# A change to a kernel

A Trainium2 kernel in raw Bass. Each change is traced through the code before it is run; then its result is given, and at the end why.

## The inputs

From the reference program:

~~~python
D_MODEL = 1024
BATCH = 1
SEQ = 1024
DEPTH = 1
N_ATTN_HEADS = 8
HEAD_DIM = 64
ATTN_WIDTH = N_ATTN_HEADS * HEAD_DIM
CONV_GROUPS = 8
CONV_WIDTH = 512
CONV_K = 3
D_FF = 4 * D_MODEL
PLE_DIM = 256
Q_BLOCK = 128
EPS = 1e-6
SPLIT_SIZES = (ATTN_WIDTH, ATTN_WIDTH, ATTN_WIDTH, CONV_WIDTH, CONV_WIDTH, CONV_WIDTH, D_MODEL, D_MODEL)
SPLIT_POINTS = tuple(int(v) for v in np.cumsum(SPLIT_SIZES)[:-1])
D_IN = sum(SPLIT_SIZES)
DEPTH_2 = 2
N_MEM = 256
BLOCK_Q = 128
MIX_WIDTH = D_MODEL
MEM_WIDTH = D_MODEL // 4
MAIN_WIDTH = MIX_WIDTH - MEM_WIDTH
MEM_HEADS = 4
MEM_DIM = MEM_WIDTH // MEM_HEADS
MLA_V = 64
MLA_HEADS = MAIN_WIDTH // MLA_V
MLA_NOPE = 64
MLA_ROPE = 32
MLA_QK = MLA_NOPE + MLA_ROPE
Q_LORA = 384
KV_LORA = 256
ROPE_THETA = 10000.0
MAX_POS_OFFSET = 4096
FOX_DIM = 64
FOX_HEADS = MAIN_WIDTH // FOX_DIM
N_A = (DEPTH_2 + 1) // 2
N_B = DEPTH_2 // 2
A_IN = Q_LORA + KV_LORA + MLA_ROPE + MEM_WIDTH + MIX_WIDTH
_drawn_inputs = setup_inputs
def setup_inputs(seed=0):
    out = dict(first_inputs(seed))
    for name, value in second_inputs(seed + 1).items():
        if name != "x":
            out[name + "_2"] = value
    return out
def setup_inputs(seed=0):
    import zlib
    import numpy as np
    out = dict(_drawn_inputs(seed))
    spreads = {}
    factors = {'g_ple': 8.0,
     'norm_pre_2': 5.145,
     'norm_post_2': 7.744,
     'mem_norm_2': 8.0,
     'q_norm_a_2': 8.0,
     'kv_norm_a_2': 8.0}
    for name, (base, spread) in spreads.items():
        noise = np.random.default_rng([zlib.crc32(name.encode()), seed]).standard_normal(out[name].shape)
        drawn = base * np.exp(spread * noise) if base else spread * noise
        out[name] = __import__('jax').numpy.asarray(drawn.astype(out[name].dtype))
    for name, factor in factors.items():
        out[name] = (out[name] * factor).astype(out[name].dtype)
    return out
~~~

## The kernel

This version passes the check below. Parts that the changes do not touch are left out, as marked.

~~~python
from contextlib import ExitStack
import numpy as np
import concourse.bass as bass
from concourse import mybir
F32 = mybir.dt.float32
F32R = mybir.dt.float32r
I32 = mybir.dt.int32
ALU = mybir.AluOpType
ACT = mybir.ActivationFunctionType
AX = mybir.AxisListType
P = 128
S = 1024
D = 1024
KT = D // P
HALF = 512
N_MEM = 256
EPS = 1e-6
SB_PAIRS = 4
# ... lines 19 to 22 left out
FOX_PAIRS = 6
MAIN_TILES = 6
# ... lines 25 to 29 left out
C_ID, C_ONE, C_TRI, C_REST = 0, 128, 256, 384
C_MASK01, C_CAP, C_NEG = 512, 768, 1024
# ... lines 32 to 34 left out
N_CONST = 1554
# ... lines 36 to 47 left out
class Tally:
    def __init__(self):
        self.counts = {}
    def now(self, what):
        return self.counts.get(what if isinstance(what, str) else id(what), 0)
    def take(self, what, k=1):
        before = self.now(what)
        self.counts[what if isinstance(what, str) else id(what)] = before + k
# ... lines 56 to 62 stand in the diff
    def sem(name):
        return ctx.enter_context(nc.semaphore(name))
    con = sb("con", [P, N_CONST], F32)
    vec = sb("vec", [P, N_VEC], F32)
    tri_r = sb("tri_r", [P, P], F32R)
    rest_r = sb("rest_r", [P, P], F32R)
    id_r = sb("id_r", [P, P], F32R)
    neg_r = sb("neg_r", [P, 2, 256], F32R)
    zero_r = sb("zero_r", [P, P], F32R)
    neg_flat = neg_r[:, :, :].rearrange("p a b -> p (a b)")
# ... lines 73 to 81 left out
    hh = sb("hh", [P, KT, S], F32R)
    hl = sb("hl", [P, KT, S], F32R)
# ... lines 84 to 87 left out
    def at(unit, name, shape, dt, extra=0):
        with ExitStack() as s:
            if unit or extra:
                s.enter_context(nc.sbuf_tensor(name + "_below", [P, unit * UNIT // 4 + extra // 4], F32))
            t = s.enter_context(nc.sbuf_tensor(name, shape, dt))
        return t
    assert region + UNITS * UNIT <= nc.sbuf_usable_end, (region, nc.sbuf_usable_end)
    gate_t = z_t
    ident, ones = con[:, C_ID:C_ID + P], con[:, C_ONE:C_ONE + P]
    x_t = at(0, "x_t", [P, KT, S], F32)
    y_t = at(8, "y_t", [P, KT, S], F32)
# ... lines 99 to 114 stand in the diff
    cv = at(19, "cv", [P, S], F32)
    mix_t = at(16, "mix_t", [P, KT, S], F32)
# ... lines 117 to 126 left out
    km_h = [at(18 + 2 * i, f"km_h{i}", [P, 2, N_MEM], F32R) for i in range(2)]
    km_l = [at(18 + 2 * i, f"km_l{i}", [P, 2, N_MEM], F32R, 2048) for i in range(2)]
# ... lines 129 to 143 left out
    trig = at(18, "trig", [P, S], F32)
# ... lines 145 to 156 stand in the diff
    ps = ctx.enter_context(nc.psum_tensor("ps", [P, 2, S], F32))
    aux = ctx.enter_context(nc.psum_tensor("aux", [P, 2, HALF], F32))
    ob = ctx.enter_context(nc.psum_tensor("ob", [P, 2, HALF], F32))
    init_in, x_in, p_in, m_in, pos_in, xold_in = map(sem, ("init_in", "x_in", "p_in", "m_in", "pos_in", "xold_in"))
    raw_in, out_in = [sem(f"raw_in{i}") for i in range(2)], [sem(f"out_in{i}") for i in range(4)]
    ot_out, spill_done, end_out = map(sem, ("ot_out", "spill_done", "end_out"))
    w_high, w_split, slab_begun, work_done = map(sem, ("w_high", "w_split", "slab_begun", "work_done"))
    work_free = [sem(f"work_free{i}") for i in range(2)]
    act_end, dve_end, act_chain, dve_chain = map(sem, ("act_end", "dve_end", "act_chain", "dve_chain"))
    const_ready = sem("const_ready")
    high_ready, tile_ready, tile_split = map(sem, ("high_ready", "tile_ready", "tile_split"))
    sq_ready, sq_used, rt_ready, diag_ready = map(sem, ("sq_ready", "sq_used", "rt_ready", "diag_ready"))
    nt_ready, nh_ready, norm_ready = map(sem, ("nt_ready", "nh_ready", "norm_ready"))
    upd_ready, final_ready = map(sem, ("upd_ready", "final_ready"))
# ... lines 171 to 176 stand in the diff
    ahead_ready, fox_ready = map(sem, ("ahead_ready", "fox_ready"))
    gate_out, gate_in = [sem(f"gate_out{i}") for i in range(2)], sem("gate_in")
    block = ctx.enter_context(nc.Block())
    def barrier(eng, t, me):
        eng.drain().then_inc(me, 1)
        n = t.next("end")
# ... lines 183 to 193 stand in the diff
        for n in range(4 * heads + 1):
            h, c = divmod(n, 4)
# ... lines 196 to 199 left out
    MEMORY = ({(1, 0): "q"}, 2)
    LATENT = ({(0, 0): "q", (0, 1): "kv", (0, 2): "vt"}, 1)
    FOX = ({(0, 0): "q", (0, 1): "k", (1, 0): "v", (1, 1): "vt"}, 2)
# ... lines 203 to 205 left out
    def _(sp):
# ... lines 207 to 242 left out
    def _(pe):
        t = Tally()
        def work():
            w = t.take("work")
            if w >= 2:
                pe.wait_ge(work_free[w % 2], w // 2)
            return w, w % 2
        def evacuated(w):
            pe.wait_ge(work_free[w % 2], w // 2 + 1)
# ... lines 252 to 256 left out
        def proj(w, sl, ks, rh, rl, n=S, ready=None):
# ... lines 258 to 269 left out
        def product(ks, rh, rl, n=S, ready=None, sl=None):
            sl = slab() if sl is None else sl
            w, slot = work()
            proj(slot, sl, ks, rh, rl, n, ready)
            return w
        def transposes(src, n):
            w, slot = work()
            for j in range(n):
                m = pe.transpose(ps[:, slot, j * P:(j + 1) * P], src[:, j * P:(j + 1) * P], ident)
            m.then_inc(work_done, 1)
            return w
        def norm_stats(ktiles, n):
# ... lines 282 to 291 left out
            m.then_inc(work_done, 1)
# ... lines 293 to 295 left out
        pe.wait_ge(init_in, 32)
# ... lines 297 to 361 stand in the diff
        for m in range(KT):
# ... lines 363 to 369 stand in the diff
        def from_split(ktiles):
            base = t.take(tile_split, ktiles)
            return lambda i: pe.wait_ge(tile_split, base + i + 1)
        ready = from_split(KT)
# ... lines 374 to 377 left out
        ready = norm_tiles(KT)
# ... lines 379 to 394 left out
        ready = from_split(2)
# ... lines 396 to 404 left out
        ready = norm_tiles(KT)
        for layer in range(2):
# ... lines 407 to 414 left out
        ready = norm_tiles(KT)
        def attend(heads, pieces, project, q_of, k_of, v_of, rows, keys_of, causal, bias=None):
# ... lines 417 to 482 left out
                    project(piece, following)
# ... lines 484 to 490 stand in the diff
            for m in range(KT):
                product(range(KT), hh, hl)
# ... lines 493 to 498 left out
        for _ in range(5):
# ... lines 500 to 516 left out
        for piece in ("q", "kv", "vt"):
# ... lines 518 to 523 left out
        ready = norm_tiles(KT)
        memory_attention(1, ready)
        product(range(KT), hh, hl)
        def fox_piece(piece, pair):
# ... lines 528 to 530 left out
            else:
# ... lines 532 to 538 stand in the diff
        output()
        assert t.now("slab") == TOTAL_SLABS, (t.now("slab"), TOTAL_SLABS)
    vcol = lambda c, rows=slice(0, P): vec[rows, c:c + 1]
    ccol = lambda c, rows=slice(0, P): con[rows, c:c + 1]
    LO, HI = slice(0, 64), slice(64, P)
    @block.scalar
    def _(act):
        t = Tally()
        def work():
            w = t.take("work")
            act.wait_ge(work_done, w + 1)
            return w, w % 2
        def skip(n=1):
            t.take("work", n)
        def evacuated(w):
            act.wait_ge(work_free[w % 2], w // 2 + 1)
        def chain(ins):
            ins.then_inc(act_chain, 1)
            act.wait_ge(act_chain, t.next(act_chain))
        def copy(out_, in_, scale=1.0):
            return act.activation(out_, in_, ACT.Copy, scale=scale)
        def take_out(dst, func=ACT.Copy, n=S, **kw):
            w, slot = work()
            act.activation(dst, ps[:, slot, 0:n], func, **kw).then_inc(work_free[slot], 1)
            return w
        def norm_stats(src, ktiles, n, d, ready=None):
# ... lines 565 to 572 left out
            act.activation(rt[:, 0:n // P], ps[:, slot, 0:n // P], ACT.Sqrt, bias=ccol(C_EPS), scale=1.0 / d).then_inc(rt_ready, 1)
            skip()
        def norm_tiles(ktiles, n, dst):
            for k in range(ktiles):
                act.wait_ge(nt_ready, t.next(nt_ready))
                copy(dst[:, k, :], nt[k % 2][:, 0:n]).then_inc(nh_ready, 1)
# ... lines 579 to 585 stand in the diff
        act.wait_ge(init_in, 32)
        act.wait_ge(x_in, 16 * KT)
# ... lines 588 to 635 stand in the diff
            w = t.take("work")
            evacuated(w)
            copy(c_h[:, j, :], cv[:, :]).then_inc(high_ready, 1)
# ... lines 639 to 695 left out
        for layer in range(2):
# ... lines 697 to 706 left out
        def attend(heads, pieces, project, keys_of, tile_of):
            def turned():
                g = t.take("pt")
                act.wait_ge(pt_done, g + 1)
                copy(pt_h[g % 2][:, :], aux[:, g % 2, :]).then_inc(pth_ready, 1)
            for now, before, piece, following in attention_steps(heads, pieces):
                groups = keys_of(before % 4) // 256 if before is not None else 0
                for i in range(2):
                    if i < groups:
                        turned()
                    if now is not None:
                        keys = keys_of(now % 4)
                        w = t.take("work")
                        j = (2 * now + i) % 4
                        act.wait_ge(nm_ready, t.next(nm_ready))
                        act.activation(prob[now % 2][i][:, 0:keys], ps[:, w % 2, 0:keys], ACT.Exp, bias=nm[:, j:j + 1],
                                       scale=1.0, accum_out=rsum[:, j:j + 1]).then_inc(work_free[w % 2], 1)
                for _ in range(2, groups):
                    turned()
                if before is not None:
                    h, c = divmod(before, 4)
                    rows = (LO, HI)[h % 2]
                    o = t.take("oa")
                    act.wait_ge(oa_done, o + 1)
                    if c == 0 and h % 2 == 0:
                        if t.now(ot_out) > 0:
                            act.wait_ge(ot_out, t.now(ot_out))
                    copy(ot[rows, c * 256:(c + 1) * 256], ob[0:64, o % 2, 0:256]).then_inc(oa_taken, 1)
                    if c == 3 and h % 2 == 1:
                        act.wait_ge(oa_taken, t.now("oa"))
                        act.dma_start(spill_out[tile_of(h // 2)], ot[:, :]).then_inc(ot_out, 16)
                        t.take(ot_out, 16)
# ... lines 739 to 746 stand in the diff
                    act.wait_ge(gate_out[m % 2], 16 * (m // 2))
                w = take_out(gt[m % 2][:, :], ACT.Silu)
                evacuated(w)
                act.dma_start(spill_gate[m], gt[m % 2][:, :]).then_inc(gate_out[m % 2], 16)
# ... lines 751 to 822 left out
        for piece in ("q", "kv", "vt"):
# ... lines 824 to 826 left out
        ready = updated()
# ... lines 828 to 833 left out
        w, slot = work()
        act.preload_act_table_set("natural_log_exp_and_others")
        act.activation(fx[:, :], ps[:, slot, :], ACT.Identity, bias=vcol(V_BF)).then_inc(work_free[slot], 1)
        evacuated(w)
        chain(act.activation(fe[:, :], fx[:, :], ACT.Abs))
        chain(act.activation(fe[:, :], fe[:, :], ACT.Exp, scale=-1.0))
# ... lines 840 to 846 stand in the diff
            elif piece == "v":
                take_out(fvt[:, :])
            else:
                w, slot = work()
                copy(vf[pair % 2][0][:, :, :], ps[:, slot, :].rearrange("p (k f) -> p k f", k=8)).then_inc(high_ready, 1)
        act.wait_ge(fox_ready, 1)
        for piece in ("q", "k", "v", "vt"):
# ... lines 854 to 857 left out
    def _(dve):
        t = Tally()
        def work():
            w = t.take("work")
            dve.wait_ge(work_done, w + 1)
            return w, w % 2
        def skip(n=1):
            t.take("work", n)
        def evacuated(w):
            dve.wait_ge(work_free[w % 2], w // 2 + 1)
# ... lines 868 to 870 left out
        def chain(ins):
            dve.wait_ge(dve_chain, link(ins))
        def low(dst, src, hi):
            return dve.tensor_tensor(dst, src, hi.bitcast(F32), ALU.subtract)
        def low_out(dst, hi, slot_src, slot):
            dve.wait_ge(high_ready, t.next(high_ready))
            low(dst, slot_src, hi).then_inc(work_free[slot], 1)
# ... lines 878 to 909 left out
        def update(ysrc, xsrc, dst, gain, ready=upd_ready):
            w, slot = norm_stats(KT, S)
            before = None
            for k in range(KT + 1):
                if k < KT:
                    now = link(dve.scalar_tensor_tensor(out=ysrc[:, k, :], in0=ysrc[:, k, :], scalar=vcol(gain + k),
                                                        in1=ps[:, slot, :], op0=ALU.mult, op1=ALU.mult))
                if k > 0:
                    dve.wait_ge(dve_chain, before)
                    dve.tensor_tensor(dst[:, k - 1, :], xsrc[:, k - 1, :], ysrc[:, k - 1, :], ALU.add).then_inc(ready, 1)
                before = now
            dve.drain().then_inc(work_free[slot], 1)
        def zero_pads(pads):
            for q in pads:
# ... lines 924 to 930 stand in the diff
                i = dve.scalar_tensor_tensor(out=q_low[rows, h, :], in0=ps[rows, slot, :], scalar=SCALE_64,
                                             in1=q_high[rows, h, :].bitcast(F32), op0=ALU.mult, op1=ALU.subtract)
            i.then_inc(work_free[slot], 1)
        dve.wait_ge(init_in, 32)
        for dst, c in ((tri_r, C_TRI), (rest_r, C_REST), (id_r, C_ID)):
# ... lines 936 to 1001 stand in the diff
            w2, slot = work()
            evacuated(w)
            dve.tensor_tensor(cu[:, 2:2 + S], ps[:, slot, :], cc[:, :], ALU.mult).then_inc(work_free[slot], 1)
# ... lines 1005 to 1068 left out
        for layer in range(2):
# ... lines 1070 to 1079 left out
        def attend(heads, pieces, project, keys_of, forget=False):
# ... lines 1081 to 1101 left out
            for now, before, piece, following in attention_steps(heads, pieces):
# ... lines 1103 to 1114 left out
                    if i + 2 < groups:
                        turned()
# ... lines 1117 to 1124 stand in the diff
            if not gates_here:
                dve.wait_ge(gate_in, 16)
# ... lines 1127 to 1140 left out
        def rope(slot, dst):
            chain(dve.tensor_tensor(dst[64:96, :], ps[64:96, slot, :], trig[64:96, :], ALU.mult))
# ... lines 1143 to 1149 stand in the diff
        a0, a1, a2 = (a[HI, :] for a in ang)
        chain(dve.tensor_copy(a0, posi[HI, :]))
# ... lines 1152 to 1157 left out
        c1 = 6.28125
# ... lines 1159 to 1167 left out
        w, slot = work()
# ... lines 1169 to 1192 left out
        for piece in ("q", "kv", "vt"):
            latent_piece(piece, 0)
        attend(MLA_HEADS, LATENT, latent_piece, lambda c: (c + 1) * 256)
# ... lines 1196 to 1206 stand in the diff
        chain(dve.tensor_copy(a_base[0:32, :], b_all[0:32, :].bitcast(F32)))
# ... lines 1208 to 1220 stand in the diff
            elif piece == "v":
                skip()
# ... lines 1223 to 1226 left out
        for piece in ("q", "k", "v", "vt"):
# ... lines 1228 to 1236 left out
    for at, a, b in cols:
# ... lines 1238 to 1243 left out
    for pair in range(SB_PAIRS):
# ... lines 1245 to 1261 left out
    for layer in range(2):
# ... lines 1263 to 1274 left out
    for pair in range(FOX_PAIRS):
# ... lines 1276 to 1281 left out
    for at, g in gains:
# ... lines 1283 to 1291 left out
    before = i[:, None] < i[None, :]
# ... lines 1293 to 1311 left out
def kernel(**inputs):
# ... lines 1313 to 1315 left out
    arrays = {
# ... lines 1317 to 1327 left out
        "pos": np.ascontiguousarray(a["positions_2"][0]),
    }
# ... lines 1330 to 1335 stand in the diff
    program(nc, *args)
    r = run_bass_kernel_spmd(nc, [arrays], core_ids=[0])
    return np.ascontiguousarray(r.results[0]["out_t"].T)[None]
~~~

## The check

Each version is built for the chip and then run in the instruction-level simulator with its race detector on. The run must end, and the outputs must be finite and agree with the reference within bounds. A version can fail by a data race, a semaphore race, a deadlock, NaN or inf, wrong values, a read of memory that it has not written, or a refusal by the build. The simulator fills memory that was never written with NaN and refuses most reads of bytes that still belong to an earlier tile.

## Change 1, to the kernel above

~~~diff
--- before.py
+++ after.py
@@ -56,7 +56,7 @@
         return before
     def next(self, what, k=1):
         return self.take(what, k) + k
-def program(nc, wall, vecs, consts, xt, pt, memt, pos, spill_x, spill_out, spill_gate, out):
+def program(nc, wall, vecs, consts, xt, pt, memt, pos, spill_x, spill_o, spill_out, spill_gate, out):
     ctx = ExitStack()
     def sb(name, shape, dt):
         return ctx.enter_context(nc.sbuf_tensor(name, shape, dt))
@@ -99,16 +99,20 @@
     sq = [at(22 + i, f"sq{i}", [P, S], F32) for i in range(2)]
     nt = [at(24 + i, f"nt{i}", [P, S], F32) for i in range(2)]
     acc = at(26, "acc", [P, S], F32)
-    o_h, o_l = at(0, "o_h", [P, 4, S], F32R), at(4, "o_l", [P, 4, S], F32R)
-    qp_h, qp_l = at(8, "qp_h", [P, 2, S], F32R), at(10, "qp_l", [P, 2, S], F32R)
-    k_h, k_l = at(12, "k_h", [P, S], F32R), at(13, "k_l", [P, S], F32R)
-    vp_h, vp_l = at(14, "vp_h", [P, 2, 8, P], F32R), at(16, "vp_l", [P, 2, 8, P], F32R)
-    zb = [at(18 + i, f"zb{i}", [P, 2, HALF], F32) for i in range(2)]
-    eb = at(20, "eb", [P, 2, HALF], F32)
-    vt = at(20, "vt", [P, S], F32)
-    sp_h = [at(21 + i, f"sp_h{i}", [P, 2, HALF], F32R) for i in range(2)]
-    sp_l = [at(23 + i, f"sp_l{i}", [P, 2, HALF], F32R) for i in range(2)]
-    pw_h, pw_l = at(25, "pw_h", [P, 2, HALF], F32R), at(26, "pw_l", [P, 2, HALF], F32R)
+    pads = [(at(8 + 4 * i, f"qp_h{i}", [P, 2, S], F32R), at(10 + 4 * i, f"qp_l{i}", [P, 2, S], F32R)) for i in range(2)]
+    ks = [(at(2 + 2 * i, f"k_h{i}", [P, S], F32R), at(3 + 2 * i, f"k_l{i}", [P, S], F32R)) for i in range(2)]
+    vs = [(at(u, f"v_h{u}", [P, 8, P], F32R), at(u + 1, f"v_l{u}", [P, 8, P], F32R)) for u in (6, 16)]
+    vts = [at(u, f"vt{u}", [P, S], F32) for u in (6, 16)]
+    op = at(0, "op", [P, 2, S], F32R)
+    op_h, op_l = op[:, 0, :], op[:, 1, :]
+    zb = [at(18 + i, f"zb{i}", [P, 2, HALF], F32) for i in range(3)]
+    pw_l = [at(18 + i, f"pw_l{i}", [P, 2, HALF], F32R) for i in range(3)]
+    eb = [at(21 + i, f"eb{i}", [P, 2, HALF], F32) for i in range(3)]
+    sp_l = [at(21 + i, f"sp_l{i}", [P, 2, HALF], F32R) for i in range(3)]
+    sp_h = [at(24 + i, f"sp_h{i}", [P, 2, HALF], F32R) for i in range(2)]
+    pw_h = at(26, "pw_h", [P, 2, HALF], F32R)
+    o_all = at(0, "o_all", [P, 2, 4, S], F32R)
+    o_h, o_l = o_all[:, 0, :, :], o_all[:, 1, :, :]
     c_h, c_l = at(8, "c_h", [P, 4, S], F32R), at(12, "c_l", [P, 4, S], F32R)
     cc = at(16, "cc", [P, S], F32)
     cu = at(17, "cu", [P, 2 + S], F32)
@@ -145,12 +149,11 @@
     qf = at(19, "qf", [P, S], F32)
     ang = [at(22 + i, f"ang{i}", [P, S], F32) for i in range(3)]
     posi = at(25, "posi", [P, S], I32)
-    qf_pad = ((qp_h, qp_l), (at(12, "qp2_h", [P, 2, S], F32R), at(14, "qp2_l", [P, 2, S], F32R)))
     kf = [(at(4 + 2 * i, f"kf_h{i}", [P, S], F32R), at(5 + 2 * i, f"kf_l{i}", [P, S], F32R)) for i in range(2)]
     vf = [(at(18 + 2 * i, f"vf_h{i}", [P, 8, P], F32R), at(19 + 2 * i, f"vf_l{i}", [P, 8, P], F32R)) for i in range(2)]
     fvt = at(0, "fvt", [P, S], F32)
     a_base, a_head, b_all = at(1, "a_base", [P, S], F32), at(2, "a_head", [P, S], F32R), at(3, "b_all", [P, S], F32R)
-    fx, fe, fone = at(12, "fx", [P, S], F32), at(13, "fe", [P, S], F32), at(14, "fone", [P, S], F32)
+    fx, fe, fone = at(4, "fx", [P, S], F32), at(5, "fe", [P, S], F32), at(6, "fone", [P, S], F32)
     y_h, y_l = at(0, "y_h", [P, KT, S], F32R), at(8, "y_l", [P, KT, S], F32R)
     gt = [at(16 + i, f"gt{i}", [P, S], F32) for i in range(2)]
     go = [at(22 + i, f"go{i}", [P, S], F32) for i in range(4)]
@@ -171,6 +174,8 @@
     ln_ready, sp_ready, sph_ready, spl_ready = map(sem, ("ln_ready", "sp_ready", "sph_ready", "spl_ready"))
     tri_done, d_ready, pwh_ready, pwl_ready = map(sem, ("tri_done", "d_ready", "pwh_ready", "pwl_ready"))
     av_done, oh_ready, o_ready = map(sem, ("av_done", "oh_ready", "o_ready"))
+    abs_ready, ea_ready, pw_ready, rest_done = map(sem, ("abs_ready", "ea_ready", "pw_ready", "rest_done"))
+    op_left, o_in = map(sem, ("op_left", "o_in"))
     nm_ready, p_ready, pn_ready, pt_done = map(sem, ("nm_ready", "p_ready", "pn_ready", "pt_done"))
     pth_ready, ptl_ready, oa_done, oa_taken = map(sem, ("pth_ready", "ptl_ready", "oa_done", "oa_taken"))
     table_ready, sin_ready, qn_ready, rope_ready = map(sem, ("table_ready", "sin_ready", "qn_ready", "rope_ready"))
@@ -183,11 +188,32 @@
         eng.wait_ge(act_end, n)
         eng.wait_ge(dve_end, n)
     SB_UNITS = []
-    for chunk in range(2):
-        for kb in range(4 * chunk + 3, -1, -1):
-            first = min(max(kb * P - chunk * HALF, 0), HALF - 256)
-            SB_UNITS.append((chunk, kb, first, HALF - first))
+    for pair in range(SB_PAIRS):
+        for chunk in range(2):
+            for kb in range(4 * chunk + 3, -1, -1):
+                first = min(max(kb * P - chunk * HALF, 0), HALF - 256)
+                SB_UNITS.append((pair, chunk, kb, first, HALF - first))
     NU = len(SB_UNITS)
+    SB_PIECES = {2: "q", 4: "k", 6: "v", 8: "vt"}
+    def sb_piece(step):
+        if 0 <= step < NU:
+            pair, u = divmod(step, NU // SB_PAIRS)
+            if u in SB_PIECES and pair + 1 < SB_PAIRS:
+                return SB_PIECES[u], pair + 1
+        return None, None
+    def sb_works(t):
+        w, z_work, piece_work = t.now("work"), {0: t.now("work")}, {}
+        for step in range(NU + 3):
+            if step + 1 < NU:
+                w += 1
+                z_work[step + 1] = w
+            if sb_piece(step)[0]:
+                w += 1
+                piece_work[step] = w
+        z_work["end"] = w + 1
+        return z_work, piece_work
+    def first_of_chunk(u):
+        return SB_UNITS[u][2] == 4 * SB_UNITS[u][1] + 3
     def attention_steps(heads, pieces):
         table, group = pieces
         steps = []
@@ -297,65 +323,75 @@
         norm_stats(KT, S)
         ready = norm_tiles(KT)
         pe.wait_ge(const_ready, 1)
-        for pair in range(SB_PAIRS):
-            for _ in range(2):
-                product(range(KT), hh, hl, ready=ready)
-                ready = None
-            w = product(range(KT), hh, hl)
-            evacuated(w)
-            w = transposes(vt, 8)
-            evacuated(w)
-            def z_unit(u):
-                chunk, kb, first, n = SB_UNITS[u]
-                w, slot = work()
-                for h in range(2):
-                    for j, (l, r) in enumerate(((k_h, qp_h), (k_l, qp_h), (k_h, qp_l))):
-                        q0 = chunk * HALF + first
-                        m = pe.matmul(ps[:, slot, h * HALF:h * HALF + n], l[:, kb * P:(kb + 1) * P],
-                                      r[:, h, q0:q0 + n], start=(j == 0), stop=(j == 2))
-                m.then_inc(work_done, 1)
-            def suffix(u, tri):
-                chunk, kb, first, n = SB_UNITS[u]
-                for h in range(2):
-                    for r in (sp_h[u % 2], sp_l[u % 2]):
-                        m = pe.matmul(aux[:, h, first:first + n], tri[:, :], r[:, h, 0:n],
-                                      start=False, stop=True, skip_group_check=True)
-                return m
-            def clear_sums():
-                for h in range(2):
-                    pe.matmul(aux[:, h, :], zero_r[:, :], neg_flat, start=True, stop=True, skip_group_check=True)
-            def av(u):
-                chunk, kb, first, n = SB_UNITS[u]
-                pe.wait_ge(pwl_ready, t.next(pwl_ready))
-                o = t.o_chunk % 2
-                if kb == 4 * chunk + 3:
-                    if t.o_chunk >= 2:
-                        pe.wait_ge(o_ready, t.o_chunk - 1)
-                    pe.matmul(ob[:, o, :], zero_r[:, :], neg_flat, start=True, stop=True, skip_group_check=True)
-                for h in range(2):
-                    for l, r in ((vp_h, pw_h), (vp_l, pw_h), (vp_h, pw_l)):
-                        m = pe.matmul(ob[:, o, first:first + n], l[:, h, kb, :], r[:, h, 0:n],
-                                      start=False, stop=True, skip_group_check=True)
-                m.then_inc(av_done, 1)
-                if kb == 0:
-                    t.o_chunk += 1
-            if pair == 0:
-                t.o_chunk = 0
-            z_unit(0)
-            for u in range(NU + 1):
-                if u + 1 < NU:
-                    z_unit(u + 1)
-                if u > 0:
-                    pe.wait_ge(d_ready, t.next(d_ready))
-                if u < NU:
-                    if SB_UNITS[u][1] == 4 * SB_UNITS[u][0] + 3:
-                        clear_sums()
-                    else:
-                        suffix(u - 1, rest_r)
-                    pe.wait_ge(spl_ready, t.next(spl_ready))
-                    suffix(u, tri_r).then_inc(tri_done, 1)
-                if u > 0:
-                    av(u - 1)
+        made = {}
+        def sb_project(piece, pair):
+            if piece == "vt":
+                evacuated(made["v", pair])
+                made[piece, pair] = transposes(vts[pair % 2], 8)
+            else:
+                made[piece, pair] = product(range(KT), hh, hl, ready=ready if (piece, pair) == ("q", 0) else None)
+        def logits(u):
+            pair, chunk, kb, first, n = SB_UNITS[u]
+            if u % (NU // SB_PAIRS) == 0:
+                evacuated(made["q", pair])
+                evacuated(made["k", pair])
+            w, slot = work()
+            k, q = ks[pair % 2], pads[pair % 2]
+            for h in range(2):
+                for j, (a, b) in enumerate(((0, 0), (1, 0), (0, 1))):
+                    q0 = chunk * HALF + first
+                    m = pe.matmul(ps[:, slot, h * HALF:h * HALF + n], k[a][:, kb * P:(kb + 1) * P],
+                                  q[b][:, h, q0:q0 + n], start=(j == 0), stop=(j == 2))
+            m.then_inc(work_done, 1)
+        def suffix(u, tri):
+            first, n = SB_UNITS[u][3:]
+            for h in range(2):
+                for r in (sp_h[u % 2], sp_l[u % 3]):
+                    m = pe.matmul(aux[:, h, first:first + n], tri[:, :], r[:, h, 0:n],
+                                  start=False, stop=True, skip_group_check=True)
+            return m
+        def clear(banks):
+            for h in range(2):
+                m = pe.matmul(banks[:, h, :], zero_r[:, :], neg_flat, start=True, stop=True, skip_group_check=True)
+            return m
+        def av(u):
+            pair, chunk, kb, first, n = SB_UNITS[u]
+            pe.wait_ge(pwl_ready, u + 1)
+            if first_of_chunk(u):
+                if t.now("chunks") > 0:
+                    pe.wait_ge(o_ready, t.now("chunks"))
+                t.take("chunks")
+                if chunk == 0:
+                    evacuated(made["vt", pair])
+                clear(ob)
+            v = vs[pair % 2]
+            for h in range(2):
+                for a, r in ((0, pw_h), (1, pw_h), (0, pw_l[u % 3])):
+                    m = pe.matmul(ob[0:64, h, first:first + n], v[a][:, kb, h * 64:(h + 1) * 64], r[:, h, 0:n],
+                                  start=False, stop=True, skip_group_check=True)
+            m.then_inc(av_done, 1)
+        for piece in ("q", "k", "v", "vt"):
+            sb_project(piece, 0)
+        logits(0)
+        clear(aux)
+        for step in range(NU + 3):
+            if step >= 3:
+                av(step - 3)
+            if step + 1 < NU:
+                logits(step + 1)
+            if 2 <= step < NU + 1:
+                u = step - 2
+                pe.wait_ge(d_ready, u + 1)
+                if first_of_chunk(u + 1):
+                    clear(aux).then_inc(rest_done, 1)
+                else:
+                    suffix(u, rest_r).then_inc(rest_done, 1)
+            if 1 <= step <= NU:
+                pe.wait_ge(spl_ready, step)
+                suffix(step - 1, tri_r).then_inc(tri_done, 1)
+            piece, pair = sb_piece(step)
+            if piece:
+                sb_project(piece, pair)
         for j in range(CONV_TILES):
             for _ in range(3):
                 product(range(KT), hh, hl)
@@ -363,7 +399,7 @@
             product(range(KT), hh, hl)
             product(range(KT), hh, hl)
             sl = slab()
-            product(range(4), o_h, o_l, sl=sl, ready=(lambda i: pe.wait_ge(o_ready, 2 * SB_PAIRS)) if m == 0 else None)
+            product(range(4), o_h, o_l, sl=sl, ready=(lambda i: pe.wait_ge(o_in, 32)) if m == 0 else None)
             product(range(4, 8), c_h, c_l, sl=sl,
                     ready=(lambda i: pe.wait_ge(tile_split, CONV_TILES)) if m == 0 else None)
         t.take(tile_split, CONV_TILES)
@@ -484,7 +520,7 @@
         def memory_attention(layer, ready):
             product(range(KT), hh, hl, ready=ready)
             attend(4, MEMORY, lambda piece, pair: product(range(KT), hh, hl),
-                   lambda h: [q[:, h % 2, :] for q in qf_pad[h // 2]], lambda h: (km_h[layer][:, h // 2, :], km_l[layer][:, h // 2, :]),
+                   lambda h: [q[:, h % 2, :] for q in pads[h // 2]], lambda h: (km_h[layer][:, h // 2, :], km_l[layer][:, h // 2, :]),
                    lambda h, kb: (vm_h[layer][:, kb, h * 64:h * 64 + 64], vm_l[layer][:, kb, h * 64:h * 64 + 64]),
                    P, lambda c: N_MEM, False)
         def gates():
@@ -532,7 +568,7 @@
                 state[piece] = product(range(KT), hh, hl)
         for piece in ("q", "k", "v", "vt"):
             fox_piece(piece, 0)
-        attend(2 * FOX_PAIRS, FOX, fox_piece, lambda h: [q[:, h % 2, :] for q in qf_pad[h // 2 % 2]], lambda h: kf[h // 2 % 2],
+        attend(2 * FOX_PAIRS, FOX, fox_piece, lambda h: [q[:, h % 2, :] for q in pads[h // 2 % 2]], lambda h: kf[h // 2 % 2],
                lambda h, kb: [v[:, kb, h % 2 * 64:h % 2 * 64 + 64] for v in vf[h // 2 % 2]],
                P, lambda c: (c + 1) * 256, True, (a_head, b_all))
         gates()
@@ -579,7 +615,7 @@
         def updated():
             base = t.take(upd_ready, KT)
             return lambda i: act.wait_ge(upd_ready, base + i + 1)
-        def q_pair(q=qp_h):
+        def q_pair(q):
             w, slot = work()
             copy(q[LO, 0, :], ps[LO, slot, :], SCALE_64)
             copy(q[HI, 1, :], ps[HI, slot, :], SCALE_64).then_inc(high_ready, 1)
@@ -588,48 +624,74 @@
         norm_stats(x_t, KT, S, D)
         norm_tiles(KT, S, hh)
         act.preload_act_table_set("natural_log_exp_and_others")
-        for pair in range(SB_PAIRS):
-            q_pair()
-            w, slot = work()
-            copy(k_h[:, :], ps[:, slot, :]).then_inc(high_ready, 1)
-            take_out(vt[:, :])
-            w, slot = work()
-            tiles = ps[:, slot, :].rearrange("p (k f) -> p k f", k=8)
-            copy(vp_h[:, 0, :, 0:64], tiles[:, :, 0:64])
-            copy(vp_h[:, 1, :, 64:P], tiles[:, :, 64:P]).then_inc(high_ready, 1)
-            d_base, spl_base, av_base = t.take(d_ready, NU), t.take(spl_ready, NU), t.take(av_done, NU)
-            for u in range(NU + 2):
-                if u < NU:
-                    n = SB_UNITS[u][3]
-                    w = t.take("work")
-                    evacuated(w)
-                    if spl_base + u > 0:
-                        act.wait_ge(spl_ready, spl_base + u)
-                    z, e = zb[u % 2][:, :, 0:n], eb[:, :, 0:n]
-                    chain(act.activation(e, z, ACT.Abs))
-                    chain(act.activation(e, e, ACT.Exp, scale=-1.0))
-                if 0 < u <= NU:
-                    nb = SB_UNITS[u - 1][3]
-                    zp = zb[(u - 1) % 2][:, :, 0:nb]
-                    act.wait_ge(d_ready, d_base + u)
-                    act.activation(zp, zp, ACT.Exp).then_inc(act_chain, 1)
-                    exp_done = t.next(act_chain)
-                if u < NU:
-                    act.activation(e, e, ACT.Ln, bias=ccol(C_ONE), scale=1.0).then_inc(ln_ready, 1)
-                if 0 < u <= NU:
-                    act.wait_ge(act_chain, exp_done)
-                    if av_base + u > 1:
-                        act.wait_ge(av_done, av_base + u - 1)
-                    copy(pw_h[:, :, 0:nb], zp).then_inc(pwh_ready, 1)
-                if u < NU:
-                    act.wait_ge(sp_ready, t.next(sp_ready))
-                    copy(sp_h[u % 2][:, :, 0:n], e).then_inc(sph_ready, 1)
-                if u >= 2 and SB_UNITS[u - 2][1] == 0:
-                    o = t.take("o_chunk")
-                    if av_base + u > 1:
-                        act.wait_ge(av_done, av_base + u - 1)
-                    c = SB_UNITS[u - 2][0]
-                    copy(o_h[:, pair, c * HALF:(c + 1) * HALF], ob[:, o % 2, :]).then_inc(oh_ready, 1)
+        def sb_take(piece, pair):
+            if piece == "q":
+                q_pair(pads[pair % 2][0])
+            elif piece == "k":
+                w, slot = work()
+                copy(ks[pair % 2][0][:, :], ps[:, slot, :]).then_inc(high_ready, 1)
+            elif piece == "v":
+                take_out(vts[pair % 2][:, :])
+            else:
+                w, slot = work()
+                copy(vs[pair % 2][0][:, :, :], ps[:, slot, :].rearrange("p (k f) -> p k f", k=8)).then_inc(high_ready, 1)
+        for piece in ("q", "k", "v", "vt"):
+            sb_take(piece, 0)
+        z_work, piece_work = sb_works(t)
+        for step in range(NU + 4):
+            a, m, b = step, step - 1, step - 2
+            if a < NU:
+                n = SB_UNITS[a][4]
+                w = z_work[a]
+                act.wait_ge(work_done, w + 1)
+                if a >= 3:
+                    act.wait_ge(rest_done, a - 2)
+                e = eb[a % 3][:, :, 0:n]
+                zsrc = ps[:, w % 2, :].rearrange("p (h q) -> p h q", h=2)
+                act.activation(e, zsrc[:, :, 0:n], ACT.Abs).then_inc(abs_ready, 1)
+            if 0 <= b < NU:
+                zb_n = zb[b % 3][:, :, 0:SB_UNITS[b][4]]
+                act.wait_ge(d_ready, b + 1)
+                act.activation(zb_n, zb_n, ACT.Exp).then_inc(pw_ready, 1)
+            if a < NU:
+                act.wait_ge(abs_ready, a + 1)
+                act.activation(e, e, ACT.Exp, scale=-1.0).then_inc(ea_ready, 1)
+            if 0 <= m < NU:
+                nm_ = SB_UNITS[m][4]
+                act.wait_ge(sp_ready, m + 1)
+                if m >= 2:
+                    act.wait_ge(rest_done, m - 1)
+                copy(sp_h[m % 2][:, :, 0:nm_], eb[m % 3][:, :, 0:nm_]).then_inc(sph_ready, 1)
+            if 0 <= b < NU:
+                act.wait_ge(pw_ready, b + 1)
+                if b >= 1:
+                    act.wait_ge(av_done, b)
+                copy(pw_h[:, :, 0:SB_UNITS[b][4]], zb_n).then_inc(pwh_ready, 1)
+            if a < NU:
+                act.wait_ge(ea_ready, a + 1)
+                act.activation(e, e, ACT.Ln, bias=ccol(C_ONE), scale=1.0).then_inc(ln_ready, 1)
+            done = step - 3
+            if 0 <= done < NU and SB_UNITS[done][2] == 0:
+                pair, chunk = SB_UNITS[done][0:2]
+                act.wait_ge(av_done, done + 1)
+                if chunk == 0 and pair > 0:
+                    act.wait_ge(op_left, 16 * pair)
+                cols = slice(chunk * HALF, (chunk + 1) * HALF)
+                copy(op_h[LO, cols], ob[0:64, 0, :])
+                copy(op_h[HI, cols], ob[0:64, 1, :]).then_inc(oh_ready, 1)
+            sent = step - 4
+            if 0 <= sent < NU and SB_UNITS[sent][1:3] == (1, 0):
+                pair = SB_UNITS[sent][0]
+                act.wait_ge(o_ready, 2 * pair + 2)
+                act.dma_start(spill_o[pair], op[:, :, :].bitcast(F32)).then_inc(op_left, 16)
+            piece, pair = sb_piece(step - 1)
+            if piece:
+                t.take("work", piece_work[step - 1] - t.now("work"))
+                sb_take(piece, pair)
+        t.take("work", z_work["end"] - t.now("work"))
+        act.wait_ge(op_left, 16 * SB_PAIRS)
+        for part in range(2):
+            act.dma_start(o_all[:, part, :, :].bitcast(F32), spill_o[:, :, part, :].rearrange("k p s -> p k s")).then_inc(o_in, 16)
         for j in range(CONV_TILES):
             take_out(cc[:, :])
             skip()
@@ -739,8 +801,8 @@
                 if piece:
                     project(piece, following)
         def memory_attention():
-            q_pair(qf_pad[0][0])
-            attend(4, MEMORY, lambda piece, pair: q_pair(qf_pad[pair][0]), lambda c: N_MEM, lambda pair: MAIN_TILES + pair)
+            q_pair(pads[0][0])
+            attend(4, MEMORY, lambda piece, pair: q_pair(pads[pair][0]), lambda c: N_MEM, lambda pair: MAIN_TILES + pair)
         def gates_to_dram():
             for m in range(KT):
                 if m >= 2:
@@ -840,7 +902,7 @@
         act.activation(fe[:, :], fe[:, :], ACT.Ln, bias=ccol(C_ONE), scale=1.0).then_inc(ln_ready, 1)
         def fox_piece(piece, pair):
             if piece == "q":
-                q_pair(qf_pad[pair % 2][0])
+                q_pair(pads[pair % 2][0])
             elif piece == "k":
                 w, slot = work()
                 copy(kf[pair % 2][0][:, :], ps[:, slot, :]).then_inc(high_ready, 1)
@@ -924,7 +986,7 @@
                 dve.memset(q[HI, 0, :].bitcast(F32), 0.0)
                 i = dve.memset(q[LO, 1, :].bitcast(F32), 0.0)
             return i
-        def q_pair(q_high=qp_h, q_low=qp_l):
+        def q_pair(q_high, q_low):
             w, slot = work()
             dve.wait_ge(high_ready, t.next(high_ready))
             for h, rows in ((0, LO), (1, HI)):
@@ -936,66 +998,77 @@
             dve.tensor_copy(dst[:, :], con[:, c:c + P])
         dve.tensor_copy(neg_flat, con[:, C_NEG:C_NEG + 512])
         dve.memset(zero_r[:, :].bitcast(F32), 0.0)
-        dve.memset(vp_h[:, 0, :, 64:P].bitcast(F32), 0.0)
-        dve.memset(vp_h[:, 1, :, 0:64].bitcast(F32), 0.0)
-        dve.memset(vp_l[:, 0, :, 64:P].bitcast(F32), 0.0)
-        dve.memset(vp_l[:, 1, :, 0:64].bitcast(F32), 0.0)
-        zero_pads((qp_h, qp_l)).then_inc(const_ready, 1)
+        zero_pads(pads[0] + pads[1]).then_inc(const_ready, 1)
         dve.wait_ge(x_in, 16 * KT)
         norm(x_t, KT, S, V_PRE, hh, hl)
-        for pair in range(SB_PAIRS):
-            q_pair()
-            w, slot = work()
-            low_out(k_l[:, :], k_h[:, :], ps[:, slot, :], slot)
-            skip()
-            w, slot = work()
-            dve.wait_ge(high_ready, t.next(high_ready))
-            tiles = ps[:, slot, :].rearrange("p (k f) -> p k f", k=8)
-            dve.tensor_tensor(vp_l[:, 0, :, 0:64], tiles[:, :, 0:64], vp_h[:, 0, :, 0:64].bitcast(F32), ALU.subtract)
-            low(vp_l[:, 1, :, 64:P], tiles[:, :, 64:P], vp_h[:, 1, :, 64:P]).then_inc(work_free[slot], 1)
-            pwl_base = t.take(pwl_ready, NU)
-            for u in range(NU + 2):
-                if 0 < u <= NU:
-                    chunk, kb, first, nb = SB_UNITS[u - 1]
-                    z = zb[(u - 1) % 2]
-                    dve.wait_ge(tri_done, t.next(tri_done))
-                    d = dve.tensor_tensor(z[:, :, 0:nb], z[:, :, 0:nb], aux[:, :, first:first + nb], ALU.subtract)
-                    if kb >= 4 * chunk:
-                        chain(d)
-                        a, b = (0, 256) if kb == 4 * chunk + 3 else (0, P)
-                        for h in range(2):
-                            d = dve.tensor_tensor(z[:, h, a:b], z[:, h, a:b], con[:, C_CAP + 256 - b:C_CAP + 256], ALU.min)
-                    d.then_inc(d_ready, 1)
-                if u < NU:
-                    chunk, kb, first, n = SB_UNITS[u]
-                    w, slot = work()
-                    z, e = zb[u % 2], eb
-                    if pwl_base + u > 1:
-                        dve.wait_ge(pwl_ready, pwl_base + u - 1)
-                    zsrc = ps[:, slot, :].rearrange("p (h q) -> p h q", h=2)
-                    dve.tensor_copy(z[:, :, 0:n], zsrc[:, :, 0:n]).then_inc(work_free[slot], 1)
-                    evacuated(w)
-                    dve.wait_ge(ln_ready, t.next(ln_ready))
-                    i = dve.scalar_tensor_tensor(out=e[:, :, 0:n], in0=z[:, :, 0:n], scalar=0.0, in1=e[:, :, 0:n],
-                                                 op0=ALU.max, op1=ALU.add)
-                    if kb >= 4 * chunk:
-                        chain(i)
-                        b = 256 if kb == 4 * chunk + 3 else P
-                        for h in range(2):
-                            i = dve.tensor_tensor(e[:, h, 0:b], e[:, h, 0:b], con[:, C_MASK01 + 256 - b:C_MASK01 + 256], ALU.mult)
-                    i.then_inc(sp_ready, 1)
-                if 0 < u <= NU:
-                    dve.wait_ge(pwh_ready, t.next(pwh_ready))
-                    low(pw_l[:, :, 0:nb], zb[(u - 1) % 2][:, :, 0:nb], pw_h[:, :, 0:nb]).then_inc(pwl_ready, 1)
-                if u < NU:
-                    dve.wait_ge(sph_ready, t.next(sph_ready))
-                    low(sp_l[u % 2][:, :, 0:n], e[:, :, 0:n], sp_h[u % 2][:, :, 0:n]).then_inc(spl_ready, 1)
-                if u >= 2 and SB_UNITS[u - 2][1] == 0:
-                    o = t.take("o_chunk")
-                    c = SB_UNITS[u - 2][0]
-                    dve.wait_ge(oh_ready, t.next(oh_ready))
-                    cols = slice(c * HALF, (c + 1) * HALF)
-                    low(o_l[:, pair, cols], ob[:, o % 2, :], o_h[:, pair, cols]).then_inc(o_ready, 1)
+        def sb_take(piece, pair):
+            if piece == "q":
+                q_pair(*pads[pair % 2])
+            elif piece == "k":
+                w, slot = work()
+                low_out(ks[pair % 2][1][:, :], ks[pair % 2][0][:, :], ps[:, slot, :], slot)
+            elif piece == "v":
+                skip()
+            else:
+                w, slot = work()
+                low_out(vs[pair % 2][1][:, :, :], vs[pair % 2][0][:, :, :],
+                        ps[:, slot, :].rearrange("p (k f) -> p k f", k=8), slot)
+        for piece in ("q", "k", "v", "vt"):
+            sb_take(piece, 0)
+        z_work, piece_work = sb_works(t)
+        for step in range(NU + 4):
+            a, m, b = step, step - 1, step - 2
+            if 0 <= b < NU:
+                pair, chunk, kb, first, n = SB_UNITS[b]
+                z = zb[b % 3]
+                dve.wait_ge(tri_done, b + 1)
+                d = dve.tensor_tensor(z[:, :, 0:n], z[:, :, 0:n], aux[:, :, first:first + n], ALU.subtract)
+                if kb >= 4 * chunk:
+                    chain(d)
+                    c0, c1 = (0, 256) if kb == 4 * chunk + 3 else (0, P)
+                    cap = con[:, C_CAP + 256 - c1:C_CAP + 256].unsqueeze(1).broadcast_to([P, 2, c1])
+                    d = dve.tensor_tensor(z[:, :, c0:c1], z[:, :, c0:c1], cap, ALU.min)
+                d.then_inc(d_ready, 1)
+            if 0 <= m < NU:
+                pair, chunk, kb, first, n = SB_UNITS[m]
+                z, e = zb[m % 3], eb[m % 3]
+                evacuated(z_work[m])
+                dve.wait_ge(ln_ready, m + 1)
+                i = dve.scalar_tensor_tensor(out=e[:, :, 0:n], in0=z[:, :, 0:n], scalar=0.0, in1=e[:, :, 0:n],
+                                             op0=ALU.max, op1=ALU.add)
+                if kb >= 4 * chunk:
+                    chain(i)
+                    c1 = 256 if kb == 4 * chunk + 3 else P
+                    mask = con[:, C_MASK01 + 256 - c1:C_MASK01 + 256].unsqueeze(1).broadcast_to([P, 2, c1])
+                    i = dve.tensor_tensor(e[:, :, 0:c1], e[:, :, 0:c1], mask, ALU.mult)
+                i.then_inc(sp_ready, 1)
+            if a < NU:
+                n, w = SB_UNITS[a][4], z_work[a]
+                dve.wait_ge(abs_ready, a + 1)
+                if a >= 3:
+                    dve.wait_ge(av_done, a - 2)
+                zsrc = ps[:, w % 2, :].rearrange("p (h q) -> p h q", h=2)
+                dve.tensor_copy(zb[a % 3][:, :, 0:n], zsrc[:, :, 0:n]).then_inc(work_free[w % 2], 1)
+            if 0 <= m < NU:
+                n = SB_UNITS[m][4]
+                dve.wait_ge(sph_ready, m + 1)
+                low(sp_l[m % 3][:, :, 0:n], eb[m % 3][:, :, 0:n], sp_h[m % 2][:, :, 0:n]).then_inc(spl_ready, 1)
+            if 0 <= b < NU:
+                n = SB_UNITS[b][4]
+                dve.wait_ge(pwh_ready, b + 1)
+                low(pw_l[b % 3][:, :, 0:n], zb[b % 3][:, :, 0:n], pw_h[:, :, 0:n]).then_inc(pwl_ready, 1)
+            done = step - 3
+            if 0 <= done < NU and SB_UNITS[done][2] == 0:
+                chunk = SB_UNITS[done][1]
+                dve.wait_ge(oh_ready, t.next(oh_ready))
+                cols = slice(chunk * HALF, (chunk + 1) * HALF)
+                low(op_l[LO, cols], ob[0:64, 0, :], op_h[LO, cols])
+                low(op_l[HI, cols], ob[0:64, 1, :], op_h[HI, cols]).then_inc(o_ready, 1)
+            piece, pair = sb_piece(step - 1)
+            if piece:
+                t.take("work", piece_work[step - 1] - t.now("work"))
+                sb_take(piece, pair)
+        t.take("work", z_work["end"] - t.now("work"))
         chain(dve.memset(cu[:, 0:2], 0.0))
         for j in range(CONV_TILES):
             w = t.take("work")
@@ -1117,8 +1190,8 @@
                 if piece:
                     project(piece, following)
         def memory_attention():
-            q_pair(*qf_pad[0])
-            attend(4, MEMORY, lambda piece, pair: q_pair(*qf_pad[pair]), lambda c: N_MEM)
+            q_pair(*pads[0])
+            attend(4, MEMORY, lambda piece, pair: q_pair(*pads[pair]), lambda c: N_MEM)
         def gates_and_output(gain, ready, gates_here):
             barrier(dve, t, dve_end)
             n_out = t.take("out_use", KT) // 4
@@ -1143,7 +1216,7 @@
             chain(dve.tensor_tensor(ps[64:96, slot, :], ps[96:P, slot, :], trig[96:P, :], ALU.mult))
             return dve.tensor_tensor(dst[64:96, :], ps[64:96, slot, :], dst[64:96, :], ALU.add)
         barrier(dve, t, dve_end)
-        zero_pads(qf_pad[0] + qf_pad[1])
+        zero_pads(pads[0] + pads[1])
         memory_attention()
         barrier(dve, t, dve_end)
         dve.wait_ge(pos_in, 16)
@@ -1196,11 +1269,11 @@
         gates_and_output(V_POST2, upd_ready, False)
         norm(x_t, KT, S, V_PRE2 + 8, hh, hl)
         barrier(dve, t, dve_end)
-        zero_pads(qf_pad[0] + qf_pad[1])
+        zero_pads(pads[0] + pads[1])
         memory_attention()
         w = t.take("work")
         chain(dve.memset(fone[:, :], 1.0))
-        dve.wait_ge(ln_ready, t.next(ln_ready))
+        dve.wait_ge(ln_ready, NU + 1)
         chain(dve.scalar_tensor_tensor(out=fe[:, :], in0=fx[:, :], scalar=0.0, in1=fe[:, :], op0=ALU.min, op1=ALU.subtract))
         chain(dve.tensor_tensor_scan(out=fx[:, :], data0=fone[:, :], data1=fe[:, :], initial=0.0, op0=ALU.mult, op1=ALU.add))
         chain(dve.tensor_copy(b_all[:, :], fx[:, :]))
@@ -1208,13 +1281,10 @@
         chain(dve.tensor_tensor(a_base[32:64, :], fx[32:64, :], b_all[32:64, :].bitcast(F32), ALU.subtract))
         chain(dve.memset(a_base[HI, :], -1.0))
         chain(dve.tensor_tensor(b_all[96:P, :], fx[96:P, :], b_all[96:P, :].bitcast(F32), ALU.subtract))
-        dve.memset(b_all[LO, :].bitcast(F32), 1.0)
-        chain(dve.memset(qf_pad[1][0][HI, 0, :].bitcast(F32), 0.0))
-        chain(dve.memset(qf_pad[1][0][LO, 1, :].bitcast(F32), 0.0))
-        dve.memset(qf_pad[1][1][HI, 0, :].bitcast(F32), 0.0).then_inc(fox_ready, 1)
+        dve.memset(b_all[LO, :].bitcast(F32), 1.0).then_inc(fox_ready, 1)
         def fox_piece(piece, pair):
             if piece == "q":
-                q_pair(*qf_pad[pair % 2])
+                q_pair(*pads[pair % 2])
             elif piece == "k":
                 w, slot = work()
                 low_out(kf[pair % 2][1][:, :], kf[pair % 2][0][:, :], ps[:, slot, :], slot)
@@ -1330,6 +1400,7 @@
     nc = bacc.Bacc("TRN2", target_bir_lowering=False, num_devices=1)
     args = [nc.dram_tensor(n, v.shape, mybir.dt.from_np(v.dtype), kind="ExternalInput").ap() for n, v in arrays.items()]
     args.append(nc.dram_tensor("spill_x", [P, KT, S], F32).ap())
+    args.append(nc.dram_tensor("spill_o", [SB_PAIRS, P, 2, S], F32).ap())
     args.append(nc.dram_tensor("spill_out", [KT, P, S], F32).ap())
     args.append(nc.dram_tensor("spill_gate", [KT, P, S], F32).ap())
     args.append(nc.dram_tensor("out_t", [D, S], F32, kind="ExternalOutput").ap())
~~~

### Trace

1. Hunks in order.
- `program` gains `spill_o`.
- Buffers are re-laid: `op` at 0-1, `ks` at 2-5, `vs`/`vts` at 6-7 and 16-17, `pads` at 8-15, `zb`/`pw_l` at 18-20, `eb`/`sp_l` at 21-23, `sp_h` at 24-25, `pw_h` at 26, and `o_all` at 0-7.
- `qf_pad` goes, and `fx, fe, fone` move from 12-14 to 4-6.
- Six semaphores are new.
- `SB_UNITS` spans all pairs (NU = 4 × 12 = 48), with `sb_works` and `sb_piece`.
- The PE, ACT and DVE loops become one pipeline; `ob` holds one head per bank.
- The output product waits `o_in`; `pads` replaces `qf_pad`.
- The FOX wait becomes `NU + 1`, and its pad re-zeroing is removed.
- A DRAM tensor `spill_o` is added.

2. Work numbering. PE issues q, k, v, vt, `logits(0)`, then in each step `logits(step + 1)` followed by any piece. With base B after four pieces, `z_work[0] = B`, step 0 gives `z_work[1] = B+1`, step 2 gives `z_work[3] = B+3` and `piece_work[2] = B+4`, and step 3 gives `z_work[4] = B+5`. This is PE's order. ACT and DVE each count four works first (DVE's `skip()` stands for v), then jump by `piece_work[step - 1] - t.now("work")`. "end" is the last number plus one. Each work frees its slot once: DVE's copy for logits, `take_out` for v, and DVE's subtraction for q, k and vt. The counts agree.

3. Does the pipeline deadlock? At PE step s:
- `av(s-3)` needs `pwl_ready` s-2, given by DVE step s-1. That needs tri of unit s-3 (PE step s-2) and the `pwh_ready` of ACT step s-1, whose `av_done` s-3 was met at PE step s-1.
- `logits(s+1)` without a piece needs the copy of unit s-1. DVE step s-1 there needs `av_done` s-3, and ACT's Abs needs `rest_done` s-3; both come from earlier PE steps.
- The rest product needs `d_ready` s-1, DVE step s, which rests on tri of unit s-2 from PE step s-1.
- Tri needs `spl_ready` s, unit s-1, also DVE step s; its Ln came from ACT step s-1.

With a piece at step 2 the piece's slot needs the copy of unit 2 (`z_work[2] = B+2`, same parity as B+4). That is DVE step 2, with no `av_done` wait yet. Then `logits(4)`, B+5, needs the copy of unit 3, DVE step 3: `av_done` 1, and `av(0)` stands ahead of `logits(4)` in PE step 3. `logits(5)`, B+6, needs the q piece freed at the end of DVE step 3, before which nothing from PE step 4 is needed. No cycle.

4. Ends of the loop. PE runs steps 0-50: last logits 47 at step 46, last tri at step 48, last rest u = 46 at step 48, last `av(47)` at step 50. ACT and DVE run to 51, so done = 47 falls at 50 and sent = 47 at 51. `rest_done` reaches 47, while ACT's largest wait is m-1 = 46. `first_of_chunk(u + 1)` has at most index 47. In bounds.

5. Three-deep shared buffers: can a write overtake a read? `eb[a % 3]` is rewritten by Abs after `act.wait_ge(rest_done, a - 2)`, meaning unit a-3 finished both suffix products (or tri and a clear). `sp_h[m % 2]` waits `rest_done` m-1, unit m-2. `zb[a % 3]` waits `av_done` a-2, unit a-3's last use of `pw_l`. `pw_h` waits `av_done` b. The subtractions into `sp_l` and `pw_l` overwrite exactly their own first input, element for element, after `sph_ready` and `pwh_ready`, which follow ACT's reads. The Trainium skill's VectorE page warns that same-engine read-after-write is not safe. The stt/mask result is read by `low` only after `sp_ready` then `sph_ready`; z is read after `evacuated(z_work[m])`; the capped D is chained. ACT's Exp and Ln wait `abs_ready` and `ea_ready`, and the copy to `pw_h` waits `pw_ready`. Closed.

6. PSUM banks. Abs and the DVE copy share a `ps` slot, but DVE waits `abs_ready` and PE waits `work_free`. For `aux`, tri then D by `tri_done`, then rest or clear by `d_ready`. For `ob`, `clear(ob)` waits `o_ready` equal to chunks begun; first unit 4 waits 1 at PE step 7, and ACT and DVE drain chunk 0 in their step 6 after `av(3)` at PE step 6. The clear starts both whole banks, so later `start=False` products accumulate as the PSUM page describes. No collision.

7. K, Q and V reuse. Pair p+1's v lands at u = 6 of pair p, after `av` of pair p-1's last unit at u = 2 on PE, whose products complete in order. `vts` shares its bytes with `v_h`; the copy into `v_h` waits `work_done` of the transposes, and PE waits `evacuated(made["v", pair])` before reading `vts`. `logits` waits q and k at each pair's first unit, and `av` waits vt. `pads` zeros precede `const_ready`, which PE waits on. Units 2-7 held `x_t`, but the first product needs every `norm_ready`, so the norm has read it all.

8. `op` and its trip. `op_h[HI]` comes from `ob[0:64, 1]`, a partition shift that the attention's `ot[rows]` copy also makes. `low(op_l[HI, cols], ob[0:64, 1, :], op_h[HI, cols])` has inputs at partitions 0 and 64. Is that legal? One input is PSUM; the Trainium skill's VectorE page gives the hang and the compiler's refusal for two SBUF inputs, so this falls outside both. The DMA goes out after `o_ready` 2·pair+2, and the next overwrite waits `op_left` 16·pair. DVE's `op_l` write follows through `oh_ready`.

9. Reload. ACT waits `op_left` 64 and then fills `o_all` over 0-7. By then ACT has waited `av_done` 48 and `o_ready` 8, so K, V and `op` have no reader. Shapes: [128, 4, 1024] on both sides, F32 bitcast on the SBUF side, so no cast. Two loads share `o_in`; PE waits for the full 32, which is safe under the DMA page's partial-count warning. A matmul then reads F32R bytes written as F32; `zero_r` is also written through a bitcast by memset, though no printed DMA does so. Whether a builder check concerns that is not shown.

10. Conv buffers `cc`, `cu`, `cv` and `c_h` cover V, `pw_l` and `pads`. DVE passed the last `oh_ready`, itself after `av_done` 48. Closed.

11. FOX. `ln_ready` totals 48 + 1, matching `NU + 1`. `fx, fe, fone` now overlap `kf` at 4-6; ACT writes `kf` only after `fox_ready`, whose memset follows the chained last read of `fx`. The pads keep their zeros, since nothing overlays 12-15 now and `q_pair` writes only the other halves. Whether other buffers of the memory attention lie at 4-6 depends on omitted layout lines; `kf` sits there beside the same shared attention buffers, but `vm` is not printed. A spill of `x_t` waiting to leave units 4-6 is also unseen.

12. Small operands. `cap` and `mask` broadcast [128, 2, c1] against z and e of the same shape and start partition. `tuple + tuple` for `zero_pads` gives four tensors. The slab order stays q, k, v per pair.

13. Weighing. No fault follows from the printed lines. The riskiest new access is the in-place `eb`/`sp_l` ring, closed by `act.wait_ge(rest_done, a - 2)`. Left over are the F32R reload under a builder check and the unseen neighbours of units 4-6. The forecast is a pass.

Verdict before the run: it passes the check (chance of passing: 77 in 100).

### Result

The version passed the check.

## Why change 1 passed

A near version read memory that it had not written, or went out of bounds:

~~~text
RuntimeError: Attempt to read data for sbuf tensor fx (id: 239) accessed memory that's potentially conflicting with
  - qp_h1 (line 92, 
~~~

From that version to this one:

~~~diff
--- before.py
+++ after.py
@@ -154,5 +154,5 @@
     fvt = at(0, "fvt", [P, S], F32)
     a_base, a_head, b_all = at(1, "a_base", [P, S], F32), at(2, "a_head", [P, S], F32R), at(3, "b_all", [P, S], F32R)
-    fx, fe, fone = at(12, "fx", [P, S], F32), at(13, "fe", [P, S], F32), at(14, "fone", [P, S], F32)
+    fx, fe, fone = at(4, "fx", [P, S], F32), at(5, "fe", [P, S], F32), at(6, "fone", [P, S], F32)
     y_h, y_l = at(0, "y_h", [P, KT, S], F32R), at(8, "y_l", [P, KT, S], F32R)
     gt = [at(16 + i, f"gt{i}", [P, S], F32) for i in range(2)]
@@ -1274,5 +1274,5 @@
         w = t.take("work")
         chain(dve.memset(fone[:, :], 1.0))
-        dve.wait_ge(ln_ready, t.next(ln_ready))
+        dve.wait_ge(ln_ready, NU + 1)
         chain(dve.scalar_tensor_tensor(out=fe[:, :], in0=fx[:, :], scalar=0.0, in1=fe[:, :], op0=ALU.min, op1=ALU.subtract))
         chain(dve.tensor_tensor_scan(out=fx[:, :], data0=fone[:, :], data1=fe[:, :], initial=0.0, op0=ALU.mult, op1=ALU.add))
@@ -1282,8 +1282,5 @@
         chain(dve.memset(a_base[HI, :], -1.0))
         chain(dve.tensor_tensor(b_all[96:P, :], fx[96:P, :], b_all[96:P, :].bitcast(F32), ALU.subtract))
-        dve.memset(b_all[LO, :].bitcast(F32), 1.0)
-        chain(dve.memset(pads[1][0][HI, 0, :].bitcast(F32), 0.0))
-        chain(dve.memset(pads[1][0][LO, 1, :].bitcast(F32), 0.0))
-        dve.memset(pads[1][1][HI, 0, :].bitcast(F32), 0.0).then_inc(fox_ready, 1)
+        dve.memset(b_all[LO, :].bitcast(F32), 1.0).then_inc(fox_ready, 1)
         def fox_piece(piece, pair):
             if piece == "q":
~~~

The place that could most easily break is the FOX wait on `ln_ready`. The old DVE loop called `t.next(ln_ready)` for every unit, so its tally stood at the right count. The new loop waits `dve.wait_ge(ln_ready, m + 1)` and never advances the tally. No printed DVE line advances it elsewhere, so the near version's `dve.wait_ge(ln_ready, t.next(ln_ready))` asks for 1, a value reached at the first of the 48 units.

DVE then reads `fx` with no order against ACT's Identity that writes it, which first waits for its product. At unit 12 those bytes still belong to `qp_h1` (`at(8 + 4 * i, ...)` with i = 1), the tensor the message names. The reading instruction is likely the `scalar_tensor_tensor` after that wait; the message names no instruction.

`NU + 1` = 49 is met only by the Ln on `fe`, which ACT issues after the chained steps that follow `fx`. The rule comes from the code: on a semaphore that is never cleared or lowered, as here, a wait for an increment must name the cumulative count up to it. The message shows the premature read.

Moving `fx, fe, fone` to units 4-6 keeps them off `pads[1]`, so the re-zeroing could go. That move alone would leave the wait at 1 (not run).

On a chip. No chip run of this version is shown, and a pass in the simulator leaves that open.

The trace in hindsight. The forecast was right. Step 11 decided it: 48 increments from the units plus one from `fe` match `NU + 1`, and `kf` waits for `fox_ready`. It did not say that the DVE tally for `ln_ready` is no longer advanced, which is what makes the literal count necessary. Step 13 ranked the `eb`/`sp_l` ring as the riskiest access instead. Steps 9 and 11 left doubts: the pass settles the F32R reload for the build and this checker, and the neighbours of units 4-6 for the simulator. Step 11 rested there on left-out layout lines.

To carry over. When a loop's waits change from a running tally to explicit indices, recount every later wait on that semaphore that still uses the tally, since a stale small target passes at once.
